# A change to a kernel

A Trainium2 kernel in raw Bass. Each change is traced through the code before it is run; then its result is given, and at the end why.

## The inputs

From the reference program:

~~~python
D_MODEL = 2048
BATCH = 1
SEQ = 512
DEPTH = 1
DEC_BATCH = 8
DEC_SEQ = 8
PAST_LEN = 4096
PAGE_SIZE = 128
N_META = 16
MIX_WIDTH = D_MODEL
GDN_HEAD_DIM = 128
GDN_HEADS = (MIX_WIDTH // 2) // GDN_HEAD_DIM
GDN_KEY_W = GDN_HEADS * GDN_HEAD_DIM
GDN_VAL_W = GDN_HEADS * GDN_HEAD_DIM
HG_HEAD_DIM = 128
HG_EXPAND = 128
HG_HEADS = (MIX_WIDTH - GDN_VAL_W) // HG_HEAD_DIM
HG_KEY_W = HG_HEADS * HG_EXPAND
HG_VAL_W = HG_HEADS * HG_HEAD_DIM
CONV_W = 4
CHUNK = 64
D_FF = 4 * D_MODEL
EPS = 1e-6
SPLIT_SIZES = (GDN_KEY_W, GDN_KEY_W, GDN_VAL_W, GDN_VAL_W, GDN_HEADS, GDN_HEADS,
               HG_KEY_W, HG_KEY_W, HG_VAL_W, HG_VAL_W)
N_IN = 2 * GDN_KEY_W + 2 * GDN_VAL_W + 2 * GDN_HEADS + 2 * HG_KEY_W + 2 * HG_VAL_W
kernel_name = "hymba_gdn_hgrn2_decoder_step"
_drawn_inputs = setup_inputs
def setup_inputs(seed: int = 0) -> dict:
    key = jax.random.key(seed)
    ks = jax.random.split(key, 20)
    f32 = jnp.float32
    nrm = lambda k, shape, s: jax.random.normal(k, shape, f32) * s
    dt = jnp.exp(jax.random.uniform(ks[9], (DEPTH, GDN_HEADS), f32)
                 * (math.log(0.1) - math.log(0.001)) + math.log(0.001))
    return {
        "x_prompt": nrm(ks[0], (BATCH, SEQ, D_MODEL), 1.0),
        "x_sample": nrm(ks[1], (DEC_BATCH, DEC_SEQ, D_MODEL), 1.0),
        "state_gdn_conv": nrm(ks[2], (DEPTH, DEC_BATCH, CONV_W - 1, 3 * GDN_KEY_W), 1.0),
        "state_gdn": nrm(ks[3], (DEPTH, DEC_BATCH, GDN_HEADS, GDN_HEAD_DIM, GDN_HEAD_DIM), 0.1),
        "state_hgrn": nrm(ks[4], (DEPTH, DEC_BATCH, HG_HEADS, HG_EXPAND, HG_HEAD_DIM), 0.5),
        "meta_tokens": nrm(ks[5], (N_META, D_MODEL), 1.0),
        "norm1_w": 1.0 + nrm(ks[6], (DEPTH, D_MODEL), 0.02),
        "w_in": nrm(ks[7], (DEPTH, D_MODEL, N_IN), D_MODEL ** -0.5),
        "conv_w": nrm(ks[8], (DEPTH, CONV_W, 3 * GDN_KEY_W), 0.5),
        "a_log": jnp.log(jax.random.uniform(ks[10], (DEPTH, GDN_HEADS), f32, 1.0, 16.0)),
        "dt_bias": dt + jnp.log(-jnp.expm1(-dt)),
        "gdn_norm_w": 1.0 + nrm(ks[11], (DEPTH, GDN_HEAD_DIM), 0.02),
        "hgrn_lb": nrm(ks[12], (DEPTH, HG_KEY_W), 0.1),
        "hgrn_norm_w": 1.0 + nrm(ks[13], (DEPTH, HG_HEAD_DIM), 0.02),
        "w_out": nrm(ks[14], (DEPTH, MIX_WIDTH, D_MODEL), MIX_WIDTH ** -0.5),
        "norm2_w": 1.0 + nrm(ks[15], (DEPTH, D_MODEL), 0.02),
        "w_up": nrm(ks[16], (DEPTH, D_MODEL, D_FF), D_MODEL ** -0.5),
        "w_down": nrm(ks[17], (DEPTH, D_FF, D_MODEL), D_FF ** -0.5),
        "final_norm_w": 1.0 + nrm(ks[18], (D_MODEL,), 0.02),
    }
def setup_inputs(seed=0):
    import zlib
    import numpy as np
    out = dict(_drawn_inputs(seed))
    spreads = {}
    factors = {'gdn_norm_w': 6.81, 'hgrn_norm_w': 6.804, 'norm2_w': 3.26, 'final_norm_w': 2.834}
    for name, (base, spread) in spreads.items():
        noise = np.random.default_rng([zlib.crc32(name.encode()), seed]).standard_normal(out[name].shape)
        drawn = base * np.exp(spread * noise) if base else spread * noise
        out[name] = __import__('jax').numpy.asarray(drawn.astype(out[name].dtype))
    for name, factor in factors.items():
        out[name] = (out[name] * factor).astype(out[name].dtype)
    return out
~~~

## The kernel

This version passes the check below. Parts that the changes do not touch are left out, as marked.

~~~python
from contextlib import ExitStack
import concourse.bass as bass
from concourse import mybir
F32 = mybir.dt.float32
F32R = mybir.dt.float32r
U8 = mybir.dt.uint8
ALU = mybir.AluOpType
ACT = mybir.ActivationFunctionType
AX = mybir.AxisListType
P = 128
D = 2048
KT = D // P
SB, ST = 8, 8
NS, NM, NP_ = SB * ST, 16, 512
T0 = NS + NM
N = T0 + NP_
HALF = N // 2
NW = 5
# ... lines 19 to 24 left out
PRE = TAPS - 1
USEQ = PRE + ST
UP0 = SB * USEQ
UW = UP0 + PRE + NM + NP_
CW = UW - PRE
# ... lines 30 to 33 left out
LEVELS = [1, 2, 4, 8, 16, 32, 64]
TN = N - NM
# ... lines 36 to 40 left out
PAIRS = UP_PAIRS + CHUNKS * KP
# ... lines 42 to 103 left out
FIRSTS = [(0, NS + 1, ST), (T0, N, 64)]
N_FIRST = sum(len(range(*r)) for r in FIRSTS)
SMALL = LEVELS[:6]
EDGE_STEPS = len(SMALL) * (3 + 2)
# ... lines 108 to 114 stand in the diff
        eng.wait_ge(steps.sem, h * steps.n + i)
    steps.done(eng.tensor_tensor(spare[:, 0:1], spare[:, 1:2], spare[:, 1:2], ALU.add), name)
class Steps:
    def __init__(self, sem, names):
        self.sem, self.names, self.n = sem, list(names), len(names)
        self.next = 0
        assert len(set(self.names)) == self.n
    def done(self, ins, name):
        assert self.names[self.next % self.n] == name, (self.names[self.next % self.n], name)
        self.next += 1
        ins.then_inc(self.sem, 1)
    def wait(self, eng, name, h):
        eng.wait_ge(self.sem, h * self.n + (self.names.index(name) + 1))
def spread(stages, first, last):
    n = len(stages)
    return {s: first + (i * (last - first)) // max(n - 1, 1) for i, s in enumerate(stages)}
# ... lines 131 to 139 stand in the diff
             **spread([f"l{b}" for b in LEVELS] + ["o", "out", "st0"], 24, 58)}
START_PE = ["turn0", "turn1", "conv_rows", "vec_rows"] + [f"turn{k}" for k in range(2, KT)] + ["rstd", "cols"]
START_ACT = ["ln", "exp", "a", "lb", "b_exp", "b_ln", "b_sig", "s_exp", "s_ln", "e_exp"]
START_DVE = ["zero", "x0", "x1", "params", "ssq0"] + [f"x{k}" for k in range(2, KT)] + ["ssum", "diag", "rstd", "lb0", "lb1", "lb2", "lb3",
             "one_lb", "dt", "clamp", "abs", "soft", "g", "b", "e_arg", "cols"]
GDN_PE = (["conv_in", "conv_out", "norms", "scores", "qs0", "ws0", "turn_v", "turn_k"] + T_STEPS[:8] + ["turn_r0"] + T_STEPS[8:]
          + ["p64", "tp64", "vn0", "o0", "st0"] + [f"{s}_{c}" for c in range(1, NW) for s in ("ws", "vn", "st", "o")]
# ... lines 147 to 157 stand in the diff
          + ["o0", "o", "osq", "oln", "oexp"])
# ... lines 159 to 165 stand in the diff
    with ctx:
        def sb(name, shape, dt=F32, stack=ctx):
            return stack.enter_context(nc.sbuf_tensor(name, shape, dt))
        def sem(name):
            return ctx.enter_context(nc.semaphore(name))
# ... lines 171 to 175 left out
        with ExitStack() as s:
            y = sb("y", [P, NW, D], stack=s)
        with ExitStack() as s:
# ... lines 179 to 186 left out
        ones = sb("ones", [P, P])
# ... lines 188 to 194 left out
        with ExitStack() as s:
# ... lines 196 to 199 left out
            ssq = sb("ssq", [P, NW, 2], stack=s)
            ssum = sb("ssum", [P, NW], stack=s)
        diag = x_tok[:, 0, 0:NW * P].rearrange("p (a b) -> p a b", a=NW)
# ... lines 203 to 208 stand in the diff
            hq, hf, hv, hz, ho = (sb(n, [P, N], stack=s) for n in ("hq", "hf", "hv", "hz", "ho"))
            last = sb("last", [P, (SB + 1) * PRE, 3], stack=s)
            hist_out = sb("hist_out", [3 * (SB + 1) * PRE, P], stack=s)
# ... lines 212 to 219 left out
            lb_tmp = sb("lb_tmp", [P, 2, HEADS], stack=s)
            conv_w = sb("conv_w_t", [P, TAPS, 3, HEADS], stack=s)
            hist_in = sb("hist_in", [3 * SB * PRE, P], stack=s)
# ... lines 223 to 228 stand in the diff
            causal = sb("causal", [P, NW, P], stack=s)
            seq_rows = sb("seq_rows", [P, SB + 1], stack=s)
            run = sb("run", [P, N], stack=s)
# ... lines 232 to 234 left out
        def at(*shape):
# ... lines 236 to 240 left out
            assert top[0] <= 12200
# ... lines 242 to 244 left out
        qkv = at(3, N)
        rs = at(2, N)
# ... lines 247 to 251 left out
        vn0 = r0T
# ... lines 253 to 255 left out
        gze = xl.rearrange("p a b -> p (a b)")[:, 0:N]
        conv_f = conv.rearrange("p a b -> p (a b)")
        gate_f = gate.rearrange("p a b -> p (a b)")
        eb, qe = (conv_f[:, i * N:i * N + N] for i in range(1, 3))
        qe_keb = tmp[:, 2 * N:2 * N + 2 * 3 * CW].rearrange("p (a n) -> p a n", a=2)
        kb, vb, keb = (gate_f[:, i * N:i * N + N] for i in range(3))
        vx = gate_f[:, 0:(SB + 1) * P].rearrange("p (a b) -> p a b", a=SB + 1)
        beta_row, b_row = (t.rearrange("p a b -> p (a b)")[:, 0:N] for t in (kdt, tT))
        go = qkv[:, 0, :]
        top[0] = 3 * CW
        hl, hb, hk = (at(N) for _ in range(3))
        hvx = at(SB + 1, P)
# ... lines 268 to 273 stand in the diff
            return part_mem[:, o:o + 2 * step].rearrange("p (a n) -> p a n", a=2)[:, :, 0:TH]
        with ExitStack() as s:
            xfin = sb("xfin", [P, KP - 1, 4, TH], stack=s)
        with ExitStack() as s:
            forms_a = sb("forms_a", [P, 3, 2, KP, TH], F32R, stack=s)
            with ExitStack() as s2:
                sq = sb("sq", [P, 2, TN], stack=s2)
# ... lines 281 to 283 left out
            with ExitStack() as s2:
# ... lines 285 to 293 left out
                stage = sb("stage", [P, FORMS + 1, TH], stack=s2)
# ... lines 295 to 313 left out
        mx = ctx.enter_context(nc.psum_tensor("mx", [P, 4, 512], F32))
# ... lines 315 to 342 left out
        s_mask = sem("masks_built")
# ... lines 344 to 390 left out
        gpe, gact, gdve, gpool = (Steps(sem("gdn_pe"), GDN_PE), Steps(sem("gdn_act"), GDN_ACT),
                                  Steps(sem("gdn_dve"), GDN_DVE), Steps(sem("gdn_pool"), GDN_POOL))
        hpe, hact, hdve = (Steps(sem("hg_pe"), HG_PE), Steps(sem("hg_act"), HG_ACT), Steps(sem("hg_dve"), HG_DVE))
# ... lines 394 to 396 left out
        dset = Steps(sem("dve_settled"), [f"l{b}" for b in SMALL[:-1]] + ["diag", "l32", "l64"])
# ... lines 398 to 404 left out
        def _(sp):
            xs, xm, xp = io["x_sample"].rearrange("b t d -> (b t) d"), io["meta_tokens"], io["x_prompt"][0]
            def load_x(q):
                cols = slice(512 * q, 512 * q + 512)
                sp.dma_start(x_tok[0:NS, 0, cols], xs[:, cols]).then_inc(s_x[q], 16)
                sp.dma_start(x_tok[NS:T0, 0, cols], xm[:, cols]).then_inc(s_x[q], 16)
                sp.dma_start(x_tok[:, 1:NW, cols], xp[:, cols].rearrange("(c p) d -> p c d", p=P)).then_inc(s_x[q], 16)
# ... lines 412 to 451 left out
            gdve.wait(sp, "last", HEADS - 1)
# ... lines 453 to 474 left out
            for i, (k0, k1) in enumerate(((4, 5), (5, KP))):
                for j in range(2):
                    rows = slice(2 * k0 + j, 2 * k1 + j - 1, 2)
                    sp.dma_start(x1_half(j, 0)[:, k0:k1, 0:NS], xT_dram[:, rows, 0:NS]).then_inc(s_xT[i], 16)
                    sp.dma_start(x1_half(j, 0)[:, k0:k1, NS:TH], xT_dram[:, rows, T0:NM + TH]).then_inc(s_xT[i], 16)
                    sp.dma_start(x1_half(j, 1)[:, k0:k1, :], xT_dram[:, rows, NM + TH:N]).then_inc(s_xT[i], 16)
# ... lines 481 to 553 left out
            for c in range(NW):
                rows = NS if c == 0 else P
                dst = ys if c == 0 else yp[c - 1]
                sp.wait_ge(s_fin_act, c + 1)
                sp.dma_start(dst[:, 0:D // 2], y[0:rows, c, 0:D // 2]).then_inc(s_out, 16)
                sp.wait_ge(s_fin_dve, c + 1)
                sp.dma_start(dst[:, D // 2:D], y[0:rows, c, D // 2:D]).then_inc(s_out, 16)
            sp.wait_ge(s_out, 32 * NW)
        @block.gpsimd
        def _(pool):
            step = [0]
            def built(ins):
                step[0] += 1
                ins.then_inc(s_mask, 1)
                pool.wait_ge(s_mask, step[0])
            def keep(ap, pattern, base, mult, op=ALU.is_ge, fill=0.0):
                built(pool.affine_select(out=ap, in_=ap, compare_op=op, fill=fill, base=base, pattern=pattern,
                                         channel_multiplier=mult))
# ... lines 572 to 580 stand in the diff
            def cols(ap, h):
                return ap[:, h * P:h * P + P]
            pool.dma_start(hist_in[:, :], cols(hist, 0)).then_inc(s_hist, 16)
            built(pool.memset(dt_bias[:, :], 0.0))
            built(pool.memset(a_exp[:, :], 0.0))
            pool.dma_start(dt_bias[HEADS:16, :], io["dt_bias"].rearrange("a n -> n a")).then_inc(s_rates, 16)
            pool.dma_start(a_exp[HEADS:16, :], io["a_log"].rearrange("a n -> n a")).then_inc(s_rates, 16)
            built(pool.memset(run[:, :], 1.0))
            built(pool.memset(seq(run)[:, :, 0:1], 0.0))
            built(pool.memset(run[:, NS:NS + 1], 0.0))
            built(pool.memset(run[:, T0:N].rearrange("p (c t) -> p c t", c=4)[:, :, 0:1], 0.0))
            built(pool.memset(causal[:, :, :], 1.0))
# ... lines 593 to 632 left out
            def hist_load(h):
                gpe.wait(pool, "conv_in", h)
                pool.dma_start(hist_in[:, :], cols(hist, h + 1)).then_inc(s_hist, 16)
# ... lines 636 to 647 left out
            def gdn_side(h, first):
                gact.wait(pool, "conv_out", h)
                settle(pool, pool_spare[:, 0:2], gset, "hist_out", h)
                pool.dma_start(cols(hist_s, h), hist_out[0:3 * SB * PRE, :]).then_inc(s_hist_out, 16)
                pool.dma_start(cols(hist_p, h), hist_out[3 * SB * PRE:, :]).then_inc(s_hist_out, 16)
                gdve.wait(pool, "at", h)
                for b in INV[:-1]:
                    if b == 2:
                        if not first:
                            gpe.wait(pool, "p32", h - 1)
# ... lines 658 to 672 left out
                pool.dma_start(mixed(h, 0), go[:, :]).then_inc(s_gmix, 16)
            def hg_side(h):
# ... lines 675 to 681 left out
                hdve.wait(pool, f"sc_{NW - 1}", h)
# ... lines 683 to 685 left out
                hdve.wait(pool, "a16", h)
# ... lines 687 to 689 left out
                hdve.wait(pool, "y", h)
                settle(pool, pool_spare[:, 2:4], hset, "y", h)
                if not (isinstance(h, int) and h == HEADS - 1):
                    pool.dma_start(mixed(h, HEADS), ho[:, :]).then_inc(s_hmix, 16)
                hdve.wait(pool, "sb", h)
# ... lines 695 to 721 left out
            for m in range(KT):
# ... lines 723 to 727 left out
                if m == 0:
                    pool.tensor_copy(sq_sum[:, :], sq[:, 0, :]).then_inc(s_sqs, 1)
                elif m < KT - 1:
                    pool.wait_ge(s_sqs, m)
                    pool.tensor_tensor(sq_sum[:, :], sq_sum[:, :], sq[:, m % 2, :], ALU.add).then_inc(s_sqs, 1)
# ... lines 733 to 774 left out
        def bank(i, a, n, rows=P):
# ... lines 776 to 787 left out
        def _(pe):
            mm = pe.matmul
# ... lines 790 to 829 left out
                if k % UK == UK - 1:
                    ins.then_inc(s_unit, 1)
            pe.wait_ge(s_mask, 1)
            def warm(n):
# ... lines 834 to 840 stand in the diff
                if k < KT:
                    turn_x(k)
                if k == 1:
                    warm(WARM_AT[k])
# ... lines 845 to 847 left out
            def spread_rstd():
                cdve.wait(pe, "diag", 0)
                cdve.wait(pe, "x15", 0)
                mm(bank(0, 0, T0), ones[:, :], diag[:, 0, 0:T0], start=True, stop=True)
# ... lines 852 to 861 stand in the diff
                cact.wait(pe, "e_exp", 0)
                for c in range(NW):
                    pe.transpose(bank(0, 16 * c, 16), win(b_rows, c), ident[0:16, 0:16])
                for c in range(NW):
                    ins = pe.transpose(bank(1, 16 * c, 16), win(bag2, c), ident[0:16, 0:16])
                cpe.done(ins, "cols")
# ... lines 868 to 873 left out
            def gdn(stage, h, first):
                W = lambda steps, name: steps.wait(pe, name, h)
                if stage in ("gates", "gates_z"):
                    pass
                elif stage == "conv_out":
                    W(gdve, "last")
                    if not first:
                        hdve.wait(pe, "sb", h - 1)
                    gpe.done(pe.transpose(bank(0, 0, P, 3 * (SB + 1) * PRE), last[:, :, :].rearrange("p q j -> p (q j)"),
                                          ident[:, :]), "conv_out")
                elif stage == "norms":
                    W(gact, "square")
# ... lines 886 to 893 stand in the diff
                    for o, right, made in ((0, kb, "kb"), (NW * P, qkv[:, 0, :], "qn")):
                        W(gdve, made)
                        for c in range(NW):
                            ins = mm(mxf[:, o + c * P:o + c * P + P], win(qkv[:, 1, :], c), win(right, c),
                                     start=True, stop=True)
                    gpe.done(ins, "scores")
                elif stage == "turn_v":
                    W(gdve, "at")
                    gpe.done(turns(0, lambda c: win(vb, c), range(1, NW)), "turn_v")
                elif stage == "turn_k":
                    W(gdve, "qkd")
                    gpe.done(turns(1, lambda c: win(qkv[:, 1, :], c), range(NW)), "turn_k")
                elif stage in ("qs0", "ws0"):
# ... lines 907 to 963 left out
                elif stage == "stb":
# ... lines 965 to 967 left out
                    for i in range(2):
                        half = slice(32 * i, 32 * i + 32)
# ... lines 970 to 975 left out
                elif stage[:2] == "vn":
                    c = int(stage[3:])
                    W(gdve, f"r_{c}")
                    gpe.done(mm(bank(1, P * (c - 1), P), tT[:, c, :], r, start=True, stop=True), stage)
                elif stage[:3] == "st_":
                    c = int(stage[3:])
                    W(gact, f"vn_{c}")
                    gpe.done(mm(bank(2, P * (c - 1), P), kdt[:, c, :], vn, start=True, stop=True), stage)
                    if c == 1:
                        W(gdve, "o0")
                    mm(bank(3, P * (c - 1), P), sc[:, (c - 1) % 2, :], win(qe, c), start=True, stop=False)
                    gpe.done(mm(bank(3, P * (c - 1), P), vn, qkd[:, c, :], start=False, stop=True), f"o_{c}")
                else:
# ... lines 989 to 995 stand in the diff
                    if next_first is not None:
                        conv_in(next_first, False)
                elif stage in ("gates", "gates_b"):
                    pass
                elif stage == "turn_v":
                    gact.wait(pe, "oln", h)
                    hpe.done(turns(0, lambda c: win(hv, c), range(NW)), "turn_v")
                elif stage == "turn_k":
                    W(hdve, "kd")
                    if next_first is not None:
                        gdve.wait(pe, "conv_in", next_first)
                    hpe.done(turns(2, lambda c: win(hkd, c), range(NW)), "turn_k")
# ... lines 1008 to 1033 left out
                elif stage == "o":
# ... lines 1035 to 1037 left out
                    for b in range(SB):
                        mm(bank(2, ST * b, ST), hstate[:, b, :], hqe[:, ST * b:ST * b + ST], start=b == 0,
                           stop=False, skip_group_check=True)
                    ins = mm(bank(2, 0, T0), hvt[:, 0, :], ha[:, 0, 0:T0], start=False, stop=True, skip_group_check=True)
                    hpe.done(ins, "o0")
                    for c in range(1, NW):
                        mm(bank(3, P * (c - 1), P), hvt[:, c, :], ha[:, c, :], start=True, stop=False)
                        ins = mm(bank(3, P * (c - 1), P), hsc[:, c - 1, :], win(hqe, c), start=False, stop=True)
                    hpe.done(ins, "o")
                elif stage == "st0":
                    for i in range(2):
                        half = slice(32 * i, 32 * i + 32)
                        ins = mm(bank(i, 0, 512), hkdt[half, 0, :], hvx[half, 4 * i:4 * i + 4, :], start=True, stop=True)
                    hpe.done(ins, "st0")
# ... lines 1052 to 1058 stand in the diff
                    gdve.wait(pe, "sc_4", h - 1)
                n_ = 3 * SB * PRE
                gpe.done(pe.transpose(bank(2, 0, n_), hist_in[:, :], ident[0:n_, 0:n_]), "conv_in")
            def mixer_at(stages, run_stage, j):
# ... lines 1063 to 1192 left out
            def turn_tiles(c, m0, m1):
                n_ = NS if c == 0 else P
                for m in range(m0, m1):
# ... lines 1196 to 1198 left out
                    rows = xfin[:, m // 2, 2 * j:2 * j + 2, :] if m < KT - 2 else z[:, (PAIRS - 1) % 2, 2 * j:2 * j + 2, :]
# ... lines 1200 to 1220 left out
        def _(act):
# ... lines 1222 to 1248 left out
            act.wait_ge(s_mask, 5)
            cdve.wait(act, "params", 0)
            def dump(n):
                q, c = n // NW, n % NW
                rows = T0 if c == 0 else P
# ... lines 1254 to 1257 left out
                A(main[1][0:rows, :, :], x_tok[0:rows, c, 1024 * q:1024 * q + 1024].rearrange("p (a n) -> p a n", a=2),
                  ACT.Square, accum_out=ssq[0:rows, c, q:q + 1]).then_inc(s_dump, 1)
# ... lines 1260 to 1276 left out
            def small():
# ... lines 1278 to 1284 left out
                cdve.wait(act, "clamp", 0)
# ... lines 1286 to 1295 left out
            def gdn(stage, h, first):
                W = lambda steps, name: steps.wait(act, name, h)
                done = gact.done
                if stage == "gates":
                    W(gdve, "conv_2")
                    if not first:
                        hdve.wait(act, "y", h - 1)
                    done(A(gate, conv, ACT.Exp, scale=-1.0), "exp")
                    W(gdve, "clamp")
                    done(A(gate, gate, ACT.Ln, bias=1.0), "ln")
                    W(gact, "ln")
                    done(A(gate, gate, ACT.Exp, scale=-1.0), "sig")
                    W(gpe, "conv_out")
                    if not first:
                        act.wait_ge(s_hist_out, h * 32)
                    done(A(hist_out[:, :], bank(0, 0, P, 3 * (SB + 1) * PRE), ACT.Copy), "conv_out")
                    act.wait_ge(s_evac, h * 8 + 5)
                    done(A(gze, gz[:, :], ACT.Exp, scale=-1.0), "zexp")
                elif stage == "gates_z":
# ... lines 1315 to 1321 stand in the diff
                    done(A(decay, decay, ACT.Exp), "decay")
                    act.wait_ge(s_rows, h * 32 + 32)
                    done(A(eb, b_row, ACT.Exp), "eb")
                elif stage == "norms":
                    W(gpe, "norms")
                    done(A(rs.rearrange("p a (b n) -> p (a b) n", b=2), mx[:, :, 0:HALF], ACT.Ln, bias=eps[:, :]), "rln")
                    W(gact, "rln")
                    done(A(rs, rs, ACT.Exp, scale=-0.5), "rexp")
                elif stage == "turn_v":
                    W(gpe, "turn_v")
                    done(A(vbt, wins(0, 4), ACT.Copy), "vt")
                elif stage == "turn_r0":
                    W(gpe, "turn_r0")
# ... lines 1335 to 1346 left out
                elif stage == "vn0":
                    W(gpe, "vn0")
                    done(A(vn0, bank(1, 384, P), ACT.Copy), "vn0")
# ... lines 1350 to 1353 left out
                elif stage[:3] == "st_":
                    c = int(stage[3:])
                    W(gpe, f"o_{c}")
                    done(A(win(go, c), bank(3, P * (c - 1), P), ACT.Copy), f"o_{c}")
# ... lines 1358 to 1364 stand in the diff
                    W(gact, "oln")
                    done(A(rs[:, 1, :], rs[:, 1, :], ACT.Exp, scale=-0.5), "oexp")
            def rows_load(h):
                for i, row in enumerate((beta_row, b_row)):
                    act.dma_start(row, rows_dram[i, h:h + 1, :].to_broadcast([P, N])).then_inc(s_rows, 16)
            def decays(b, h):
                hdve.wait(act, f"arg{b}", h)
                v = h_arg[:, (0 if b < 8 else NS if b == 8 else T0):N]
                hact.done(A(v, v, ACT.Exp), f"e{b}")
            def hg(stage, h):
                W = lambda steps, name: steps.wait(act, name, h)
                done = hact.done
# ... lines 1377 to 1403 left out
                elif stage == "turn_k":
                    decays(2, h)
                elif stage[0] == "l":
                    b = int(stage[1:])
                    if 1 < b < LEVELS[-1]:
                        decays(2 * b, h)
                elif stage == "o":
                    W(hpe, "o0")
                    done(A(ho[:, 0:T0], bank(2, 0, T0), ACT.Copy), "o0")
                    W(hpe, "o")
                    done(A(prompt(ho[:, :]), wins(3, 4), ACT.Copy), "o")
# ... lines 1415 to 1421 stand in the diff
                    W(hact, "oln")
                    done(A(hl, hl, ACT.Exp, scale=-0.5), "oexp")
            def split_hi(n):
                k = K_ORDER[n]
                if k in (7, 15):
                    src = go if k == 7 else ho
                    (gdve if k == 7 else hdve).wait(act, "y", HEADS - 1)
# ... lines 1429 to 1469 left out
            def square(m):
# ... lines 1471 to 1473 left out
                A(two(sq[:, m % 2, :]), x1_tile(m), ACT.Square).then_inc(s_sq, 1)
# ... lines 1475 to 1548 left out
            def u_square(p, n):
# ... lines 1550 to 1555 left out
                A(ub[:, p % 2, (4 if n else 0):(7 if n else 4):(2 if n else 3), :], part[:, 2 * n:2 * n + 2, :], ACT.Square).then_inc(s_sqr, 1)
            def z_finish(p, r):
# ... lines 1558 to 1561 left out
                rows = z[:, p % 2, 2 * r:2 * r + 2, :]
                A(two(zsq[:, r, :]), rows, ACT.Square).then_inc(s_zq, 1)
                act.wait_ge(s_zq, 2 * e + r + 1)
                A(rows, rows, ACT.Copy, scale=final_w[:, 2 * e + r:2 * e + r + 1]).then_inc(s_zf, 1)
# ... lines 1566 to 1670 left out
            for c in range(NW):
                rows = NS if c == 0 else P
                act.wait_ge(s_fin_pe, c + 1)
                src = mx[0:rows, 0:2, :] if c % 2 == 0 else main[0][0:rows, :, :]
                A(y[0:rows, c, 0:D // 2].rearrange("p (a n) -> p a n", a=2), src, ACT.Copy,
                  scale=fin[0:rows, c:c + 1]).then_inc(s_fin_act, 1)
        @block.vector
        def _(dve):
            dve.memset(dve_spare[:, :], 0.0)
            TT, TS, STT = dve.tensor_tensor, dve.tensor_scalar, dve.scalar_tensor_tensor
            def lo(u_, ring, base=None):
                dve.wait_ge(s_hi, u_ + 1)
                TT(w_lo[:, ring % 2], w_raw[:, ring], w_hi[:, ring % 2].bitcast(F32), ALU.subtract).then_inc(s_lo, 1)
            def first_lo(j):
                dve.wait_ge(s_hi, j + 1)
                TT(w_lo[:, j, :, 0:2 * HEADS], w_raw[:, j, :, 0:2 * HEADS], w_hi[:, j, :, 0:2 * HEADS].bitcast(F32),
                   ALU.subtract).then_inc(s_lo, 1)
            def k_lo(src, k, n_, scale=None):
                dve.wait_ge(s_k_hi, n_ + 1)
                if scale is None:
                    TT(h_lo[:, k, :], src, h_hi[:, k, :].bitcast(F32), ALU.subtract).then_inc(s_k_lo, 1)
                else:
                    STT(h_lo[:, k, :], src, scale, h_hi[:, k, :].bitcast(F32), ALU.mult, ALU.subtract).then_inc(s_k_lo, 1)
# ... lines 1694 to 1759 left out
            def small_end():
                cpe.wait(dve, "cols", 0)
                dve.tensor_copy(b_col[:, :, :], bank(0, 0, 16 * NW).rearrange("p (c n) -> p c n", c=NW))
                cdve.done(dve.tensor_copy(e_col[:, :, :], bank(1, 0, 16 * NW).rearrange("p (c n) -> p c n", c=NW)), "cols")
            def evacuate(tile, j, h):
# ... lines 1765 to 1773 left out
                TT(u[:, j, UP0 + PRE + n1:UW], p[:, 1, :], rstd[:, HALF:N], ALU.mult).then_inc(s_evac, 1)
            def convolve(j, h):
                o = conv[:, j, :]
                for t in range(TAPS):
# ... lines 1778 to 1782 left out
                    if t == 0:
                        dve.wait_ge(s_evac, h * 8 + (2 + j))
                        gdve.wait(dve, "conv_in", h)
# ... lines 1786 to 1793 left out
            def gdn(stage, h, first):
                W = lambda steps, name: steps.wait(dve, name, h)
                done = gdve.done
                if stage == "gates":
# ... lines 1798 to 1800 left out
                    for c in range(NW):
                        ins = TS(decay[:, c, :], win(b_row, c), pick(b_col[:, c, :], h + HEADS), 0.0,
                                 ALU.subtract, ALU.min)
                    done(ins, "diff")
                    W(gact, "exp")
                    done(TS(gate, gate, BIG, None, ALU.min), "clamp")
                    W(gact, "zexp")
                    done(TS(gze, gze, BIG, None, ALU.min), "zclamp")
                    W(gact, "sig")
                    s_in = lambda a, j: a[:, j, 0:UP0].rearrange("p (b t) -> p b t", b=SB)[:, :, 0:ST]
# ... lines 1811 to 1816 stand in the diff
                    W(gact, "decay")
                    done(TT(decay, decay, causal[:, :, :], ALU.mult), "dm")
                    W(gdve, "qkv")
                    done(TT(vb, qkv[:, 2, :], beta_row, ALU.mult), "vb")
                    W(gact, "rexp")
                    done(TT(qkv[:, 1, :], qkv[:, 1, :], rs[:, 1, :], ALU.mult), "kn")
                    W(gdve, "kn")
                    done(TT(kb, qkv[:, 1, :], beta_row, ALU.mult), "kb")
                    done(STT(qkv[:, 0, :], qkv[:, 0, :], float(P) ** -0.5, rs[:, 0, :], ALU.mult, ALU.mult), "qn")
                elif stage == "rows":
                    W(gact, "eb")
# ... lines 1828 to 1872 left out
                elif stage == "tp64":
                    W(gpe, "tp64")
                    o = tT[0:64, 1:, 64:P]
                    done(TT(o, o, wins(1, NW, 64)[0:64, 1:, :], ALU.subtract), "tt64")
                elif stage == "vn0":
                    W(gact, "vn0")
                    W(gpe, "scores")
                    done(TS(vx[:, SB, :], vn0, seq_rows[:, SB:SB + 1], None, ALU.mult), "vx0")
                elif stage == "st0":
                    W(gpe, "st0")
                    if not first:
                        dve.wait_ge(s_gsc_out, h * 16)
                    done(dve.tensor_copy(sc[:, 0, :], bank(2, 0, P)), "sc_0")
# ... lines 1886 to 1891 stand in the diff
                elif stage[:2] == "ws":
                    c = int(stage[3:])
                    W(gpe, stage)
                    done(TT(r, vbt[:, c - 1, :], bank(0, P * (c - 1), P), ALU.subtract), f"r_{c}")
# ... lines 1896 to 1911 left out
            def level_arg(i, h):
                b = LEVELS[i]
                if i:
                    hdve.wait(dve, f"kk{LEVELS[i - 1]}", h)
# ... lines 1916 to 1919 left out
            def level_ops(i, h):
                b = LEVELS[i]
                o = level(h_arg, b)
                hact.wait(dve, f"e{b}", h)
                if i:
                    hpe.wait(dve, f"l{LEVELS[i - 1]}", h)
# ... lines 1926 to 1964 left out
            def hg(stage, h, nxt):
# ... lines 1966 to 2015 left out
                elif stage == "diag":
                    dve.wait_ge(s_mask, MASK_STEPS + EDGE_STEPS)
                    W(hact, "eb")
                    done(TT(hqe, hq[:, :], heb, ALU.mult), "qe")
                    W(hact, "zsig")
                    done(TT(hz[:, :], hz[:, :], ho[:, :], ALU.mult), "zs")
                elif stage[0] == "l":
                    i = LEVELS.index(int(stage[1:]))
                    if i:
                        take_level(i - 1, h)
# ... lines 2026 to 2031 stand in the diff
                    done(TT(hstate[:, :, :], hstate[:, :, :], last_.to_broadcast([P, SB, P]), ALU.mult), "sb_scale")
                    W(hpe, "st0")
                    W(hdve, "sb_scale")
                    done(TT(hstate[:, :, :], hstate[:, :, :], wins(0, SB), ALU.add), "sb")
                elif stage == "out":
                    W(hact, "oexp")
                    done(STT(ho[:, :], ho[:, :], hg_w, hl, ALU.mult, ALU.mult), "y1")
                    W(hdve, "y1")
                    W(hdve, "zs")
                    done(TT(ho[:, :], ho[:, :], hz[:, :], ALU.mult), "y")
            def history(h):
                gpe.wait(dve, "conv_in", h)
# ... lines 2044 to 2052 left out
                gdve.done(dve.tensor_copy(last[:, n_:n_ + PRE, :].rearrange("p q j -> p j q"), u[:, :, UW - PRE:UW]), "last")
            def split_lo(n):
# ... lines 2055 to 2057 left out
                if k in (7, 15):
                    src = go if k == 7 else ho
                    TT(h_lo[:, k, 0:NS], src[:, 0:NS], h[:, 0:NS], ALU.subtract)
                    TT(h_lo[:, k, NS:TN], src[:, T0:N], h[:, NS:TN], ALU.subtract).then_inc(s_k_lo, 1)
                else:
                    TT(h_lo[:, k, 0:TN], h_lo[:, k, 0:TN].bitcast(F32), h, ALU.subtract).then_inc(s_k_lo, 1)
            def head(h, first):
                for j in range(16):
# ... lines 2066 to 2076 left out
                    if first and j == 0:
                        take_rstd()
                        dve.wait_ge(s_mask, MASK_STEPS)
# ... lines 2080 to 2245 left out
            def mlp_lo(p, i):
# ... lines 2247 to 2254 left out
                TT(w_lo[:, u_ % 2], src, hi_slot(u_).bitcast(F32), ALU.subtract).then_inc(s_lo, 1)
# ... lines 2256 to 2288 left out
            def u_forms(p, n):
                g = ub[:, p % 2]
                if n == 0:
                    dve.wait_ge(s_sqr, 2 * p + 2)
                    TT(g[:, 1:6:4, :], g[:, 3:7:3, :], g[:, 0:4:3, :], ALU.subtract).then_inc(s_uf, 1)
                else:
                    dve.wait_ge(s_uf, 3 * p + 1)
                    TT(g[:, 2, :], g[:, 6, :], g[:, 1, :], ALU.subtract).then_inc(s_uf, 1)
                    dve.wait_ge(s_uf, 3 * p + 2)
                    TT(g[:, 7, :], g[:, 4, :], g[:, 2, :], ALU.subtract).then_inc(s_uf, 1)
# ... lines 2299 to 2306 left out
            def step_lo(t, group):
# ... lines 2308 to 2311 left out
                TT(lo_, lo_.bitcast(F32) if t == 1 else stage[:, 4:8, :] if group else stage[:, 0:3, :],
                   f[:, :, 0, q, :].bitcast(F32), ALU.subtract).then_inc(s_flo, 1)
# ... lines 2314 to 2385 left out
            TT(sq_sum[:, :], sq_sum[:, :], sq[:, (KT - 1) % 2, :], ALU.add).then_inc(s_sqs, 1)
# ... lines 2387 to 2408 left out
            for c in range(NW):
                rows = NS if c == 0 else P
# ... lines 2411 to 2456 left out
~~~

## The check

Each version is built for the chip and then run in the instruction-level simulator with its race detector on. The run must end, and the outputs must be finite and agree with the reference within bounds. A version can fail by a data race, a semaphore race, a deadlock, NaN or inf, wrong values, a read of memory that it has not written, or a refusal by the build. The simulator fills memory that was never written with NaN and refuses most reads of bytes that still belong to an earlier tile.

## Change 1, to the kernel above

~~~diff
--- before.py
+++ after.py
@@ -108,7 +108,7 @@
 X_LAG = 4
 WARM = 18
 WARM_AT = {1: 7, 4: 11}
-MASK_STEPS = 5 + 2 + 4 + 5 + 4 + 1 + len(LEVELS) * 3 + len(SMALL) * 2 + NW
+MASK_STEPS = 6 + 2 + 4 + 5 + 4 + 1 + len(LEVELS) * 3 + len(SMALL) * 2 + NW
 def settle(eng, spare, steps, name, h):
     i = steps.names.index(name)
     if i or not isinstance(h, int) or h:
@@ -131,9 +131,9 @@
 INV = [b for b in LEVELS if b > 1]
 T_STEPS = [f"{s}{b}" for b in INV[:-1] for s in ("p", "tp")]
 BLOCKS_64 = (0, 64)
-GDN_STAGES = {"gates": 0, "conv_out": 4, "gates_z": 8, "norms": 16, "rows": 17, "scores": 21, "qs0": 23, "ws0": 24, "turn_v": 24, "turn_k": 24,
-              "p2": 25, "tp2": 26, "p4": 27, "tp4": 28, "p8": 29, "tp8": 30, "p16": 31, "tp16": 32, "turn_r0": 33,
-              "p32": 34, "tp32": 35, "p64": 37, "tp64": 38, "vn0": 39, "st0": 40,
+GDN_STAGES = {"gates": 0, "conv_out": 4, "gates_z": 8, "norms": 17, "rows": 18, "scores": 22, "qs0": 24, "ws0": 25, "turn_v": 25, "turn_k": 25,
+              "p2": 26, "tp2": 27, "p4": 28, "tp4": 29, "p8": 30, "tp8": 31, "p16": 32, "tp16": 33, "turn_r0": 34,
+              "p32": 35, "tp32": 36, "p64": 37, "tp64": 38, "vn0": 39, "st0": 40,
               "ws_1": 42, "vn_1": 44, "st_1": 45, "ws_2": 46, "vn_2": 47, "st_2": 48,
               "ws_3": 51, "vn_3": 52, "st_3": 53, "ws_4": 54, "vn_4": 55, "st_4": 56, "stb": 58, "out": 61}
 HG_STAGES = {"gates": 0, "conv_in": 5, "gates_b": 8, "turn_v": 10, "turn_k": 18, "stw": 20, "diag": 22,
@@ -147,11 +147,11 @@
           + ["stb", "out"])
 GDN_ACT = (["exp", "ln", "sig", "conv_out", "zexp", "zln", "square", "zsig", "decay", "eb", "rln", "rexp", "vt"] + [f"p{b}" for b in INV[:-2]] + ["r0", "p32", "p64", "vn0"]
            + [f"{s}_{c}" for c in range(1, NW) for s in ("vn", "o")] + ["osq", "oln", "oexp"])
-GDN_DVE = (["conv_in", "conv_0", "conv_1", "conv_2", "last", "diff", "clamp", "zclamp", "qkv", "zs", "dm", "vb", "kn",
+GDN_DVE = (["conv_in", "conv_0", "conv_1", "conv_2", "last", "diff", "clamp", "zclamp", "qkv", "sq", "sq_rest", "zs", "dm", "vb", "kn",
             "kb", "qn", "keb", "qe", "at", "qkd", "tt0", "tt1", "tr1", "o0s", "r0", "kd", "t2", "tr2", "t4", "tr4", "t8", "tr8", "t16", "tr16", "t32", "tr32", "sb_scale"]
            + ["tt64", "vx0", "sc_0", "o0"] + [f"{s}_{c}" for c in range(1, 3) for s in ("r", "sc")] + ["vx"]
            + [f"{s}_{c}" for c in range(3, NW) for s in ("r", "sc")]
-           + ["sb", "y1", "y"])
+           + ["osq", "osq_rest", "sb", "y1", "y"])
 GDN_POOL = [f"x{b}" for b in INV[:-1]]
 HG_PE = ["turn_v", "turn_k", "stw", "diag"] + [f"l{b}" for b in LEVELS] + ["o0", "o", "out", "st0"]
 HG_ACT = (["exp", "zexp", "ln", "lnlb", "sig", "zln", "zsig", "eb", "kdexp", "vt"] + [f"e{b}" for b in LEVELS]
@@ -159,7 +159,7 @@
 LEVEL_DVE = [s for i, b in enumerate(LEVELS[1:]) for s in (["diag"] * (b == 64) + [f"a{LEVELS[i]}", f"q{b}", f"kk{b}"] + ([f"arg{2 * b}"] if b < 64 else []))]
 HG_DVE = (["clamp", "zclamp", "g", "b", "k0", "k", "kdarg", "kd", "arg1", "firsts", "vx", "kdt", "kk1", "arg2", "sc_0"]
           + [f"sc_{c}" for c in range(1, NW)] + ["qe", "zs"] + LEVEL_DVE + ["a64"]
-          + ["y1", "y", "sb_scale", "sb"])
+          + ["osq", "osq_rest", "y1", "y", "sb_scale", "sb"])
 HG_POOL = ["zero", "spread"]
 def hymba_kernel(nc, io):
     ctx = ExitStack()
@@ -203,6 +203,8 @@
         with ExitStack() as s:
             part_mem = sb("part_mem", [P, 15536], stack=s)
         with ExitStack() as s:
+            tmp_r = sb("tmp_r", [P, 12200], F32R, stack=s)
+        with ExitStack() as s:
             tmp = sb("tmp", [P, 12200], stack=s)
             u = sb("u", [P, 3, UW], stack=s)
             gz = sb("gz", [P, N], stack=s)
@@ -223,6 +225,7 @@
             masks = sb("masks", [P, len(LEVELS), P], stack=s)
             pmask = sb("pmask", [P, len(SMALL), 32], U8, stack=s)
             hblk = sb("hblk", [P, NW, 64], stack=s)
+            ones_r = sb("ones_r", [P, P], F32R, stack=s)
             fmask = sb("fmask", [P, N_FIRST], U8, stack=s)
             edge = sb("edge", [P, 64], stack=s)
             hfirst = sb("hfirst", [P, N_FIRST], stack=s)
@@ -268,6 +271,10 @@
         heb, hkd, h_arg, hkk, hqe = (at(N) for _ in range(5))
         hqq = at(HALF)
         hvt, hkdt, ha, hsc = (at(NW, P) for _ in range(4))
+        q_rest, k_rest, o_rest = conv_f[:, 0:N], keb, gze
+        q_low, k_low, sq_hi, o_low, ho_hi, ho_low = (
+            tmp_r[:, o:o + n] for o, n in ((0, N), (3 * CW + 2 * N, N), (6 * CW + 3 * N, 2 * N), (6 * CW + 5 * N + 2 * NW * P, N),
+                                           (3 * CW + 5 * N + (SB + 1) * P, N), (3 * CW + 6 * N + (SB + 1) * P, N)))
         bag, bag1, bag2 = (conv_f[0:16, i * N:i * N + N] for i in range(3))
         def early_part(m):
             o, step = PART_AT[m]
@@ -572,9 +579,10 @@
             built(pool.memset(ones[:, :], 1.0))
             built(pool.memset(ident[:, :], 0.0))
             keep(ident[:, :], [[-1, P]], 0, 1, ALU.not_equal, 1.0)
+            built(pool.tensor_copy(ones_r[:, :], ones[:, :]))
             built(pool.memset(eps[:, :], EPS))
             built(pool.memset(pool_spare[:, :], 0.0))
-            assert step[0] == 5
+            assert step[0] == 6
             hist = io["state_gdn_conv"][0].rearrange("b j (t n) -> (b j t) n", t=3)
             hist_s = io["conv_sample"][0].rearrange("b j (t n) -> (b j t) n", t=3)
             hist_p = io["conv_prompt"][0].rearrange("b j (t n) -> (b j t) n", t=3)
@@ -834,7 +842,7 @@
                 for _ in range(n):
                     mm(main[0][:, 0, 0:P], ones[:, :], ones[:, :], start=True, stop=True)
             warm(WARM)
-            pe.wait_ge(s_mask, 5)
+            pe.wait_ge(s_mask, 6)
             for k in range(KT + X_LAG):
                 if k == 4:
                     warm(WARM_AT[k])
@@ -852,10 +860,11 @@
                 for c in range(1, NW):
                     ins = mm(bank(0, w0(c), P) if c < 4 else bank(1, 0, P), ones[:, :], diag[:, c, :], start=True, stop=True)
                 cpe.done(ins, "rstd")
-            def token_sums(i, src):
+            def token_sums(i, high, rest):
                 for half in range(2):
-                    ins = mm(mx[:, i + half, 0:HALF], ones[:, :], src[:, half * HALF:half * HALF + HALF],
-                             start=True, stop=True)
+                    cols = slice(half * HALF, half * HALF + HALF)
+                    mm(mx[:, i + half, 0:HALF], ones_r[:, :], high[:, cols], start=True, stop=False)
+                    ins = mm(mx[:, i + half, 0:HALF], ones_r[:, :], rest[:, cols], start=False, stop=True)
                 return ins
             def small_cols():
                 cdve.wait(pe, "b", 0)
@@ -886,8 +895,9 @@
                     W(gact, "conv_out")
                     if not first:
                         hact.wait(pe, "oln", h - 1)
-                    token_sums(0, rs[:, 0, :])
-                    gpe.done(token_sums(2, rs[:, 1, :]), "norms")
+                    W(gdve, "sq_rest")
+                    token_sums(0, sq_hi[:, 0:N], q_low)
+                    gpe.done(token_sums(2, sq_hi[:, N:2 * N], k_low), "norms")
                 elif stage == "rows":
                     pass
                 elif stage == "scores":
@@ -989,7 +999,8 @@
                     assert stage == "out"
                     W(gact, "osq")
                     W(gdve, "sb")
-                    gpe.done(token_sums(0, rs[:, 0, :]), "out")
+                    W(gdve, "osq_rest")
+                    gpe.done(token_sums(0, sq_hi[:, 0:N], o_low), "out")
             def hg(stage, h, next_first):
                 W = lambda steps, name: steps.wait(pe, name, h)
                 if stage == "conv_in":
@@ -1052,7 +1063,8 @@
                 else:
                     assert stage == "out"
                     W(hact, "osq")
-                    hpe.done(token_sums(2, h_arg), "out")
+                    W(hdve, "osq_rest")
+                    hpe.done(token_sums(2, ho_hi, ho_low), "out")
             def conv_in(h, first):
                 pe.wait_ge(s_hist, h * 16 + 16)
                 if not first:
@@ -1315,7 +1327,7 @@
                     W(gdve, "zclamp")
                     done(A(gze, gze, ACT.Ln, bias=1.0), "zln")
                     W(gdve, "qkv")
-                    done(A(rs, qkv[:, 0:2, :], ACT.Square), "square")
+                    done(A(sq_hi.rearrange("p (a n) -> p a n", a=2), qkv[:, 0:2, :], ACT.Square), "square")
                     W(gact, "zln")
                     done(A(gze, gze, ACT.Exp, scale=-1.0), "zsig")
                     W(gdve, "diff")
@@ -1358,7 +1370,7 @@
                     if c == NW - 1:
                         W(gact, f"o_{c}")
                         W(gdve, "o0")
-                        done(A(rs[:, 0, :], go, ACT.Square), "osq")
+                        done(A(sq_hi[:, 0:N], go, ACT.Square), "osq")
                 elif stage == "out":
                     W(gpe, "out")
                     done(A(halves(rs[:, 1, :]), sums(0), ACT.Ln, bias=eps[:, :], scale=1.0 / P), "oln")
@@ -1415,7 +1427,7 @@
                     if h < HEADS - 1:
                         rows_load(h + 1)
                     W(hact, "o")
-                    done(A(h_arg, ho[:, :], ACT.Square), "osq")
+                    done(A(ho_hi, ho[:, :], ACT.Square), "osq")
                 elif stage == "out":
                     W(hpe, "out")
                     done(A(halves(hl), sums(2), ACT.Ln, bias=eps[:, :], scale=1.0 / P), "oln")
@@ -1811,6 +1823,14 @@
                     for j in range(3):
                         TT(seq(qkv[:, j, :]), s_in(conv, j), s_in(gate, j), ALU.mult)
                     done(TT(qkv[:, :, NS:N], conv[:, :, UP0:CW], gate[:, :, UP0:CW], ALU.mult), "qkv")
+                    W(gdve, "qkv")
+                    TT(q_rest, qkv[:, 0, :], qkv[:, 0, :], ALU.mult)
+                    done(TT(k_rest, qkv[:, 1, :], qkv[:, 1, :], ALU.mult), "sq")
+                elif stage == "gates_z":
+                    W(gdve, "sq")
+                    W(gact, "square")
+                    TT(q_low, q_rest, rs[:, 0, :], ALU.subtract)
+                    done(TT(k_low, k_rest, rs[:, 1, :], ALU.subtract), "sq_rest")
                 elif stage == "norms":
                     W(gact, "zsig")
                     done(TT(gz[:, :], gz[:, :], gze, ALU.mult), "zs")
@@ -1886,6 +1906,12 @@
                     dve.tensor_copy(go[:, NS:T0], bank(3, NS, NM))
                     done(TT(go[:, 0:NS], go[:, 0:NS], bank(3, 0, NS), ALU.add), "o0")
                 elif stage == "stb":
+                    W(gact, "o_4")
+                    W(gpe, "tp32")
+                    done(TT(o_rest, go, go, ALU.mult), "osq")
+                    W(gdve, "osq")
+                    W(gact, "osq")
+                    done(TT(o_low, o_rest, rs[:, 0, :], ALU.subtract), "osq_rest")
                     W(gpe, "stb")
                     W(gdve, "sb_scale")
                     done(TT(state[:, :, :], state[:, :, :], wins(0, SB), ALU.add), "sb")
@@ -2026,6 +2052,13 @@
                         level_ops(i, h)
                     if i == len(LEVELS) - 1:
                         take_level(i, h)
+                elif stage == "o":
+                    W(hact, "o")
+                    W(hpe, "l64")
+                    done(TT(hkk, ho[:, :], ho[:, :], ALU.mult), "osq")
+                    W(hdve, "osq")
+                    W(hact, "osq")
+                    done(TT(ho_low, hkk, h_arg, ALU.subtract), "osq_rest")
                 elif stage == "st0":
                     W(hpe, "o")
                     last_ = seq(heb)[:, :, ST - 1:ST]
~~~

### Trace

1. Hunks in order.
 - MASK_STEPS goes from 5 to 6.
 - GDN_STAGES slots move later by one, from norms to tp32.
 - GDN_DVE gains sq, sq_rest, osq and osq_rest. HG_DVE gains osq and osq_rest.
 - `tmp_r` (F32R, 12200 columns) is opened and closed just before `tmp`. `ones_r` is added.
 - Views are added: q_rest, k_rest, o_rest, q_low, k_low, sq_hi, o_low, ho_hi, ho_low.
 - Pool builds `ones_r`, and PE waits for s_mask 6.
 - `token_sums` becomes two accumulating matmuls per half, in mx banks i and i+1.
 - PE norms and both out stages wait for the rest.
 - Three ACT squares write F32R views.
 - DVE gains work in gates, gates_z, stb and hg "o".

2. Addresses. N = 64+16+512 = 592; USEQ = 11, UP0 = 88, UW = 88+3+16+512 = 619, CW = 616. `tmp_r` and `tmp` have the same size, and the first is released before the second is taken, the same idiom as `part_mem`. The growth is `ones_r`, 512 bytes per partition. With conv and gate taking 6·CW = 3696 words, qkv is at 3696 and rs at 5472 to 6656. `sq_hi` starts at 6CW+3N = 5472, so it is rs. `q_low` at 0 is q_rest. `k_low` at 1848+1184 lies on keb. Hg starts at 1848: hl, hb and hk reach 3624, hvx 4776, heb 5368, hkd 5960, h_arg 6552, hkk 7144, hqe 7736. `ho_hi` is 1848+2960+1152 = 5960, which is h_arg. `ho_low` is 6552, which is hkk. `o_low` is 6656+1280 = 7936. It equals gze if exactly two [NW,P] blocks stand between rs and xl; those lines are left out.

3. Mask counts. Pool now does ones 1, ident 2, keep 3, ones_r 4, eps 5, spare 6. ACT still waits for 5: is eps then built? It is the fifth step and each step waits for its own count, so yes. PE's 6 covers ones_r, which was copied after ones was waited for. The assert and MASK_STEPS both moved by one.

4. Operands. The F32R operands are written under F32R names: ones_r by Pool, sq_hi and ho_hi by ACT, the lows by DVE. Each matmul has 296 columns in one bank of its own, start=True then start=False, so the sum is high plus remainder. The Trainium skill's PSUM page says the first matmul clears its bank's bits and the second adds; the four groups take different banks. Values: DVE takes the product minus the rounded square, so accuracy is kept. Every column of qkv is covered, 0 to 64 by seq and 64 to 592 by the second form.

5. Step order. DVE calls run gates (qkv, sq), gates_z (sq_rest), norms (zs, dm…): this matches GDN_DVE. At stb, sc_4 comes before osq, osq_rest, sb. Hg: a64 at l64, then "o", then "out" y1, y, then st0: it matches. Semaphore totals follow from the list lengths, so head 0, a middle head and head 7 count alike.

6. Gates. Does q_rest overwrite conv while it is read? ACT's exp read it before "clamp", and the qkv products are waited for by `W(gdve, "qkv")`. gate likewise: "sig" is waited for before qkv. k_low is read by PE norms; keb is written later by DVE, after kn's `W(gact, "rexp")`, which follows rln, which waits for gpe norms. The conv words are next rewritten by DVE past that same wait. Closed.

7. Deadlock in gates_z: DVE waits for ACT square, which waits for zclamp and qkv, both from DVE gates, already issued. At stb DVE waits for ACT osq, which needs PE o_4 and DVE o0; neither needs DVE stb. PE's stb stage comes before PE out, which alone waits for osq_rest. In hg "o", ACT osq depends on hpe "o" and not on the new DVE steps. No cycle is printed.

8. stb data. go is read by DVE. The prompt columns come from ACT o_1 to o_4, waited for through o_4. DVE's own o0 is covered through PE's `if c == 1: W(gdve, "o0")` before o_1. o_rest on gze: Pool and PE used xl there. `W(gpe, "tp32")` follows p32, and Pool's own reuse test for xl names p32 as the last reader, so this agrees. After PE out, ACT's next zexp follows oln, which waited for gpe out; Pool's next x2 waits for gdve "at" of the next head. hvt and hqq of hg overlap 7936 to 8528: ACT evacuates hvt after oln, and PE's hg turn_v itself waits for oln.

9. Hg "o". hkk is rewritten after `W(hpe, "l64")`, so the level matmuls have read it. ho is waited for by `W(hact, "o")`, and o0 is an earlier count on the same semaphore. h_arg is read after hact osq. PE out reads 5960 to 7144 and ACT oln waits for it, so the next gdn head's ACT and DVE writers come after.

10. A DMA writer remains. `rows_load(h + 1)` is issued in ACT's "o" stage, before osq, and fills beta_row and b_row, the first 592 words of kdt and tT. Do these lie on hkk, 6552 to 7144? That would race with DVE's osq and PE out. Blocks after rs, if 640 words each, start at 6656, 7296, 7936 (xl), 8576, 9216, 9856 and on. The load waits for hpe "o" but not for st0, which reads the first block of hkdt at 8672 to 8800, so 8576 is excluded in the passing kernel. That leaves 6656, 7296, 9216 or 9856 upward; only the first overlaps hkk. The at() lines that place kdt and tT are left out, so this stays an open possibility, not a finding.

11. Last head. `early_part` also maps words of the same memory, with PART_AT left out. PE's out read is followed by oln, oexp and y for every consumer waiting on y; an earlier partial write over 7936 or 6552 cannot be tested on the printed lines.

12. Weighing. No printed line shows a failure: counts, aliases, waits and step lists agree. The riskiest new access is hkk as ho_low. `W(hpe, "l64")` closes its earlier readers, and hact oln closes the next head's compute writers; against the rows DMA only the hidden placement decides. The forecast is a pass, with a data race as the alternative.

Verdict before the run: it passes the check (chance of passing: 66 in 100).

### Result

The version read memory that it had not written, or went out of bounds.

~~~text
RuntimeError: Attempt to read data for sbuf tensor tmp (id: 28) accessed memory that's potentially conflicting with
  - tmp_r (line 168, 
~~~

## Trying a fix

The message refuses a read under `tmp` (id 28) of bytes last written under `tmp_r`; line 168 belongs to `tmp_r` and is the `return` in `sb`. The rest is cut. ACT's "square" now writes `sq_hi`, columns 5472 to 6656 of `tmp_r`. After `W(gact, "square")`, DVE's "gates_z" subtracts `rs[:, 0, :]` and `rs[:, 1, :]`: the same bytes, named in `tmp`. No write under `tmp` comes between; "rln" rewrites `rs` only later. This is the first printed such read, so likely the one refused. "stb" repeats it with `rs[:, 0, :]` after "osq", and hg "o" with `h_arg` after `ho_hi`. Each subtraction has to read through the writer's tensor, as the kernel does with `w_hi[...].bitcast(F32)`. Keeping ACT's output in `tmp` would lose the rounded high part.

~~~diff
--- before.py
+++ after.py
@@ -1830,6 +1830,6 @@
                     W(gdve, "sq")
                     W(gact, "square")
-                    TT(q_low, q_rest, rs[:, 0, :], ALU.subtract)
-                    done(TT(k_low, k_rest, rs[:, 1, :], ALU.subtract), "sq_rest")
+                    TT(q_low, q_rest, sq_hi[:, 0:N].bitcast(F32), ALU.subtract)
+                    done(TT(k_low, k_rest, sq_hi[:, N:2 * N].bitcast(F32), ALU.subtract), "sq_rest")
                 elif stage == "norms":
                     W(gact, "zsig")
@@ -1912,5 +1912,5 @@
                     W(gdve, "osq")
                     W(gact, "osq")
-                    done(TT(o_low, o_rest, rs[:, 0, :], ALU.subtract), "osq_rest")
+                    done(TT(o_low, o_rest, sq_hi[:, 0:N].bitcast(F32), ALU.subtract), "osq_rest")
                     W(gpe, "stb")
                     W(gdve, "sb_scale")
@@ -2059,5 +2059,5 @@
                     W(hdve, "osq")
                     W(hact, "osq")
-                    done(TT(ho_low, hkk, h_arg, ALU.subtract), "osq_rest")
+                    done(TT(ho_low, hkk, ho_hi.bitcast(F32), ALU.subtract), "osq_rest")
                 elif stage == "st0":
                     W(hpe, "o")
~~~

All four subtractions now read the rounded squares under the tensor that wrote them, at unchanged addresses, so counts, waits and space stay as they were. "rln" rewrites all of `rs` under `tmp` before "rexp" reads it. Left-out lines could still read part of `hkk`, `h_arg` or `xl` under `tmp` before rewriting it, and the rows DMA could land on `ho_low` if `kdt` or `tT` lies there. These hidden risks keep the chance moderate. Chance of passing: 66 in 100.

The patched version passed the check.

The run confirms that reading the rounded squares under the name of their writer satisfies the check; the patched version was not run on a chip. The patch only quiets the check: addresses, bits and waits stay as they were, and nothing of the change is given up. No run tested a hunk alone, so the "stb" and "o" ones are not proven singly. The race feared in the forecast, over left-out lines, was not reported.

## Why change 1 failed

The rule comes from the check's statement: most reads of bytes that still belong to another tensor are refused, whatever the addresses and waits say. Before the change the reads of these bytes were safe because ACT wrote `rs` and `h_arg`, and PE read them, both through `tmp`. The waits `W(gact, "square")`, `W(gact, "osq")` and `W(hact, "osq")` already order the four DVE reads after the writes, so on a chip these reads would find the intended bits; not run.

The trace in hindsight. The gap opens at step 4. It checked rightly that the operands "are written under F32R names", but did not ask under which name DVE reads them back. Step 2 had already found that `sq_hi` "is rs" and that `ho_hi` "is h_arg", and treated equal addresses as settling the matter.

Step 9 repeats the gap, with "h_arg is read after hact osq": order was checked, name was not. Step 12 is then false where it says "No printed line shows a failure" and counts the aliases among what agrees: the four printed subtractions show the failure. It also calls `hkk` as `ho_low` the riskiest new access, and so passes over these four reads.

Step 10's open possibility of a DMA race over `hkk` was not borne out. The patched version keeps `ho_low` at the same place and passes, so the simulator reported no race there. Step 1's "MASK_STEPS goes from 5 to 6" holds only for the first term; the sum goes from 59 to 60, and step 3's count is not affected.

To carry over. When a change lays a second tensor over the same bytes, list for each write the tensor it goes through. To satisfy this check, which refuses most other reads, let every later read of those bytes, up to the next write, go through that tensor or a view of it, with a bitcast if the dtype differs.
